# A change to a kernel

A Trainium2 kernel in Tile for eight cores. Each change is traced through the code before it is run; then its result is given, and at the end why.

## The inputs

From the reference program:

~~~python
D_MODEL = 1024
BATCH = 1
SEQ = 1024
DEPTH = 1
PLE_DIM = 256
EPS = 1e-6
NEG = -1e30
GDN_HEADS = 4
GDN_DK = 128
GDN_DV = 128
GDN_CONV = 4
GDN_CHUNK = 64
NSA_HEADS = 8
NSA_GROUPS = 2
NSA_HPG = NSA_HEADS // NSA_GROUPS
NSA_DK = 64
NSA_DV = 64
CMP_LEN = 32
CMP_STRIDE = 16
CMP_HIDDEN = 256
SEL_BLOCK = 64
SEL_TOPN = 16
SEL_QCHUNK = 64
WINDOW = 512
WIN_QBLOCK = 128
FORCED_SCORE = 1e9
D_FF = 2816
FFN_CONV = 3
IN_SPLITS = (
    GDN_HEADS * GDN_DK,
    GDN_HEADS * GDN_DK,
    GDN_HEADS * GDN_DV,
    GDN_HEADS * GDN_DV,
    GDN_HEADS,
    GDN_HEADS,
    NSA_HEADS * NSA_DK,
    NSA_GROUPS * NSA_DK,
    NSA_GROUPS * NSA_DV,
    NSA_GROUPS * NSA_DK,
    NSA_GROUPS * NSA_DV,
    NSA_GROUPS * NSA_DK,
    NSA_GROUPS * NSA_DV,
    NSA_HEADS * 3,
    2 * D_MODEL,
)
D_IN = sum(IN_SPLITS)
kernel_name = 'hybrid_gdn_nsa_convffn_layer'
~~~

The reference program's inputs, by name, type and shape, before any split over the cores:

~~~text
x: bfloat16 [1, 1024, 1024]
p: bfloat16 [1, 1, 1024, 256]
norm_mix_pre: bfloat16 [1, 1024]
w_in: bfloat16 [1, 1024, 5408]
conv_qkv: bfloat16 [1, 4, 1536]
a_log: bfloat16 [1, 4]
dt_bias: bfloat16 [1, 4]
gdn_norm: bfloat16 [1, 128]
cmp_pos_k: bfloat16 [1, 32, 64]
cmp_w1_k: bfloat16 [1, 2048, 256]
cmp_w2_k: bfloat16 [1, 256, 64]
cmp_pos_v: bfloat16 [1, 32, 64]
cmp_w1_v: bfloat16 [1, 2048, 256]
cmp_w2_v: bfloat16 [1, 256, 64]
w_a2d: bfloat16 [1, 512, 1024]
w_b2d: bfloat16 [1, 512, 1024]
w_o: bfloat16 [1, 1024, 1024]
norm_mix_post: bfloat16 [1, 1024]
norm_ffn_pre: bfloat16 [1, 1024]
w_up: bfloat16 [1, 1024, 5632]
conv_ffn: bfloat16 [1, 3, 5632]
conv_ffn_b: bfloat16 [1, 5632]
w_down: bfloat16 [1, 2816, 1024]
norm_ffn_post: bfloat16 [1, 1024]
w_ple: bfloat16 [1, 256, 1024]
w_ple_gate: bfloat16 [1, 1024, 1024]
norm_ple_post: bfloat16 [1, 1024]
~~~

## The kernel

This version passes the check below. Parts that the changes do not touch are left out, as marked.

~~~python
import numpy as np
import ml_dtypes
from concourse import mybir
import concourse.bass as bass
from concourse.libnrt import PhysicalAddress, get_dma_mask_from_physical, logical_to_physical_core_id
F32 = mybir.dt.float32
BF = mybir.dt.bfloat16
A = mybir.ActivationFunctionType
OP = mybir.AluOpType
AX = mybir.AxisListType.X
NEG = -1e30
EPS = 1e-6
O_QA, O_KA, O_VA, O_ZA, O_BA, O_AA, O_QB = 0, 512, 1024, 1536, 2048, 2052, 2056
O_KCM, O_VCM, O_KSL, O_VSL, O_KWI, O_VWI, O_GN, O_GM = 2568, 2696, 2824, 2952, 3080, 3208, 3336, 3360
DBG = None
def input_shard_spec():
    return {}
def _consts():
    bf = ml_dtypes.bfloat16
    p = np.arange(128)[:, None]
    f = np.arange(128)[None, :]
    parts = {}
# ... lines 23 to 65 left out
    aug = np.concatenate([qa, ka, ca], 2).astype(bf)
    return cb, off, cf, aug
def kernel(tc, ins, outs):
    nc = tc.nc
    V, S, G, T, SY = nc.vector, nc.scalar, nc.gpsimd, nc.tensor, nc.sync
# ... lines 71 to 80 left out
    ds = bass.ds
    def dbg(name, ap):
        if DBG is not None:
            DBG(nc, name, ap)
    import contextlib
    seg_es = [contextlib.ExitStack()]
    def seg(set_name):
        seg_es[0].close()
        seg_es[0] = contextlib.ExitStack()
        ld = S.preload_act_table_set(set_name)
        tc.keep_in_program_order(ld)
        seg_es[0].enter_context(tc.issue_after(ld.ins))
    SET_LE, SET_SILU, SET_GELU, SET_TANH = "natural_log_exp_and_others", "silu_and_others", "gelu_apprx_tanh_and_others", "exp_and_others"
    x = ins["x"][0]
    w_in = ins["w_in"][0]
    es = contextlib.ExitStack()
    outer = contextlib.ExitStack()
# ... lines 98 to 102 left out
    def wchunk(shape, pool=None):
        pool = pool or wp
        return pool.tile(shape, BF, tag="wc", name="wc")
    CB = cst.tile([128, cb.shape[1]], BF, name="CB")
    idt = cst.tile([128, 128], BF, name="idt")
    CF = cst.tile([128, 256], F32, name="CF")
    def C(k):
        o, n = off[k]
        return CB[:, o:o + n]
    ident = idt[:]
    def bc(ap, shape):
        return ap.to_broadcast(shape)
    rows0 = cst.tile([32, 128], BF, name="rows0")
    rows1 = cst.tile([64, 128], BF, name="rows1")
    V.memset(rows0[:], 0.0)
    V.memset(rows1[:], 0.0)
    ones_b = cst.tile([128, 128], BF, name="ones_b")
    V.memset(ones_b[:], 1.0)
    epsb = cst.tile([128, 4], F32, name="epsb")
# ... lines 122 to 126 left out
    pv = cst.tile([128, 128], F32, name="pv")
    cw0 = cst.tile([128, 88], F32, name="cw0")
    cw1 = cst.tile([128, 88], F32, name="cw1")
    zm = cst.tile([128, 9], F32, name="zm")
    V.memset(zm[:], 1.0)
    V.memset(zm[:, 0:1], 0.0)
    mhalf = cst.tile([128, 1], F32, name="mhalf")
    V.memset(mhalf[:], -0.5)
    hmask = cst.tile([128, 1], F32, name="hmask")
    V.tensor_copy(hmask[:], zm[:, ds(pid, 1)])
    hfm = cst.tile([128, 1], F32, name="hfm")
    V.tensor_copy(hfm[:], zm[:, ds(half, 1)])
    YAs = keep.tile([128, 10, 130], BF, name="YAs")
    YBs = keep.tile([64, 8, 130], BF, name="YBs")
    YAr = keep.tile([128, 8, 130], BF, name="YAr")
    YA = keep.tile([128, 4, 130], BF, name="YA")
    YB = keep.tile([128, 4, 130], BF, name="YB")
    gT = keep.tile([128, 16, 130], BF, name="gT")
    xres = keep.tile([128, 8, 130], BF, name="xres")
    pT = keep.tile([128, 2, 128], BF, name="pT")
# ... lines 147 to 151 left out
    def pbank(tag, shape=None, dt=F32, bufs=None):
        return ps.tile(shape or [128, 512], dt, tag=tag, bufs=bufs, name="ps_" + tag)
    def pj(shape=None, dt=F32):
        return pbank("pj", shape, dt, 2)
    def pg(shape=None, dt=F32):
        return pbank("pg", shape, dt, 3)
    def pn(shape=None, dt=F32):
        return pbank("pn", shape, dt, 3)
    def b2(name, shape=None):
        return sb.tile(shape or [128, 1024], BF, tag="b2", bufs=4, name=name)
    def g1(name, shape=None, tag="rot", bufs=3):
        return sb.tile(shape or [128, 4, 128], BF, tag=tag, bufs=bufs, name=name)
    def g2(name):
        return g1(name, tag=name, bufs=1)
    seg(SET_LE)
    xh4 = sb.tile([4, 1024], BF, name="xh4")
    SY.dma_start(out=xh4[:], in_=x[ds((half * 512 + 1020) % 1024, 4), :])
    SY.dma_start(out=idt[:], in_=cb_d[:, 0:128])
    row8 = lambda nm: ins[nm][0].rearrange("(k p) -> k p", p=128)
    S.dma_start(out=rows0[0:8, :], in_=row8("norm_mix_pre"))
    cq = ins["conv_qkv"][0]
    for i, o in ((0, 0), (1, 512), (2, 1024)):
        S.dma_start(out=rows0[8 + 4 * i:12 + 4 * i, :], in_=cq[:, ds(gh * 128 + o, 128)])
    xts = []
    for t in range(4):
        xt = sb.tile([128, 1024], BF, tag="b2", bufs=4, name="xt")
# ... lines 178 to 180 left out
    wch = wi.tile([128, 8, 4, 128], BF, name="wch")
    wn = wi.tile([128, 8, 512], BF, name="wn")
    wtn = wi.tile([128, 8, 140], BF, name="wtn")
    wba = wi.tile([128, 8, 2], BF, name="wba")
    xT = wi.tile([128, 8, 516], BF, name="xT")
    xTn = wi.tile([128, 8, 256], BF, name="xTn")
    def wload(eng, dst, start, n):
        eng.dma_start(out=dst, in_=wv[:, :, ds(start, n)])
    wload(SY, wch[:, :, 0, :], gh * 128 + O_KA, 128)
# ... lines 190 to 202 left out
    for r, nm in enumerate(["norm_mix_post", "norm_ffn_pre"]):
        SY.dma_start(out=rows1[8 * r:8 * r + 8, :], in_=row8(nm))
    SY.dma_start(out=rows1[32:33, :], in_=ins["gdn_norm"][:, :])
    adt = sb.tile([128, 2], BF, name="adt")
    SY.dma_start(out=adt[:, 0:1], in_=ins["a_log"][0:1, ds(gh, 1)].partition_broadcast(128).rearrange("p a b -> p (a b)"))
    SY.dma_start(out=adt[:, 1:2], in_=ins["dt_bias"][0:1, ds(gh, 1)].partition_broadcast(128).rearrange("p a b -> p (a b)"))
    SY.dma_start(out=CF[:], in_=cf_d[:, :])
    SY.dma_start(out=CB[:, 128:], in_=cb_d[:, 128:])
    QA = sb.tile([68, 1024], BF, name="QA")
    KS = sb.tile([68, 1024], BF, name="KS")
    KW = sb.tile([68, 1024], BF, name="KW")
    KC = sb.tile([68, 64], BF, name="KC")
    V.memset(KC[:], 0.0)
    av = aug_d[ds(pid, 1), :, :].rearrange("a r n -> (a r) n")
    SY.dma_start(out=QA[64:68, :], in_=av[:, 0:1024])
    SY.dma_start(out=KS[64:68, :], in_=av[:, 1024:2048])
    SY.dma_start(out=KW[64:68, :], in_=av[:, 1024:2048])
    SY.dma_start(out=KC[64:68, :], in_=av[:, 2048:2112])
    posr = sb.tile([32, 128], BF, name="posr")
    SY.dma_start(out=posr[0:16, :], in_=ins["cmp_pos_k"][0].rearrange("(c e) d -> c (e d)", e=2))
    SY.dma_start(out=posr[16:32, :], in_=ins["cmp_pos_v"][0].rearrange("(c e) d -> c (e d)", e=2))
    w2 = sb.tile([128, 2, 2, 64], BF, name="w2")
    SY.dma_start(out=w2[:, 0, :, :], in_=ins["cmp_w2_k"][0].rearrange("(h p) d -> p h d", p=128))
    SY.dma_start(out=w2[:, 1, :, :], in_=ins["cmp_w2_v"][0].rearrange("(h p) d -> p h d", p=128))
    EX = sb.tile([128, 792], BF, name="EX")
    gmw = []
    def gmload(c):
        wt = wchunk([128, 8, 512])
        if c >= 2:
            G.tensor_copy(wt[0:1, 0, 0:1], EX[0:1, 0:1])
        SY.dma_start(out=wt[:], in_=wv[:, :, O_GM + 512 * c:O_GM + 512 * c + 512])
        gmw.append(wt)
# ... lines 235 to 239 left out
    NW = lambda r, k: pv[:, 8 * r + k:8 * r + k + 1]
    ssx = sb.tile([128, 5], F32, name="ssx")
    rx = sb.tile([128, 5], F32, name="rx")
    def xrms(t, xt, n):
        junk = sb.tile([128, 1024], BF, tag="junk", bufs=1, name="junk")
        S.activation(junk[0:n], xt[:], A.Square, accum_out=ssx[0:n, t:t + 1])
        S.activation(rx[0:n, t:t + 1], ssx[0:n, t:t + 1], A.Ln, scale=1.0 / 1024, bias=epsb[0:n, 0:1])
        return S.activation(rx[0:n, t:t + 1], rx[0:n, t:t + 1], A.Exp, scale=-0.5)
    nw0 = bc(pv[:, 64:72].unsqueeze(2), [128, 8, 128])
    xrms(4, xh4, 4)
    xs = sb.tile([128, 1024], BF, tag="xs", bufs=2, name="xs")
# ... lines 251 to 257 left out
    for t in range(4):
        with contextlib.ExitStack() as order:
            if last is not None:
                order.enter_context(tc.issue_after(last.ins))
            last = xrms(t, xts[t], 128)
        dgx = sb.tile([128, 128], BF, tag="dgx", bufs=2, name="dgx")
# ... lines 264 to 276 left out
    xown = sb.tile([128, 1024], BF, tag="xs", bufs=2, name="xown")
    SY.dma_start(out=xown[:], in_=x[ds(blk * 128, 128), :])
    V.tensor_copy(xTn[:], xT[:, :, ds(quart * 256 + 4, 256)])
    def proj(i):
        p = pj()
        for k in range(8):
            T.matmul(p[:], lhsT=wch[:, k, i, :], rhs=xT[:, k, 4:516], start=(k == 0), stop=(k == 7))
        return p
    dg = sb.tile([128, 3, 4, 128], BF, name="dg")
    for i in range(3):
# ... lines 287 to 289 left out
    def gproj(i):
        raw = sb.tile([128, 515], BF, tag="raw", bufs=2, name="raw")
# ... lines 292 to 296 left out
        p = proj(i)
        V.tensor_copy(raw[:, 3:515], p[:])
        q = pg()
        for c in range(4):
            T.matmul(q[:], lhsT=dg[:, i, c, :], rhs=raw[:, c:c + 512], start=(c == 0), stop=(c == 3))
        S.activation(sil[:], q[:], A.Silu)
        return sil
    seg(SET_SILU)
    kT = gproj(0)
    VS = sb.tile([128, 8, 65], BF, name="VS")
    VW = sb.tile([128, 8, 65], BF, name="VW")
    G.memset(VS[:, :, 64:65], 1.0)
    G.memset(VW[:, :, 64:65], 1.0)
    ba = sb.tile([128, 4, 2], F32, name="ba")
    gtr = sb.tile([128, 8, 3], F32, name="gtr")
    pba = pj([128, 4, 2])
    for t in range(4):
        for k in range(8):
            T.matmul(pba[:, t, :], lhsT=xT[:, k, 4 + 128 * t:132 + 128 * t], rhs=wba[:, k, :], start=(k == 0), stop=(k == 7))
    V.tensor_copy(ba[:], pba[:])
    qT = gproj(1)
    vT = gproj(2)
    sz = g1("sz", [128, 512], "sz", 1)
    p = proj(3)
    S.activation(sz[:], p[:], A.Silu)
    seg(SET_LE)
    pt = pg([128, 64], BF)
    T.transpose(pt[:], rows1[:], ident[0:64, 0:64])
    V.tensor_copy(pv[:, 8:64], pt[:, 0:56])
    QX = sb.tile([64, 8, 256], BF, name="QX")
    EXr = wi.tile([128, 8, 792], BF, name="EXr")
    QR = wi.tile([64, 8, 256], BF, name="QR")
    for m in (2, 3, 0, 1):
        p = pj([128, 256])
        for k in range(8):
            T.matmul(p[:], lhsT=wn[:, k, 128 * m:128 * m + 128], rhs=xTn[:, k, :], start=(k == 0), stop=(k == 7))
        if m == 2:
            V.tensor_copy(EX[:, 0:256], p[:])
        elif m == 3:
            for q in range(2):
                for c2 in range(2):
                    V.tensor_copy(EX[64 * c2:64 * c2 + 64, 256 + 128 * q:384 + 128 * q], p[64 * q:64 * q + 64, :].rearrange("p (n c) -> p n c", c=2)[:, :, c2])
        else:
            for j in range(2):
                V.tensor_scalar(QX[:, 2 * m + j, :], p[64 * j:64 * j + 64, :], 0.125, None, op0=OP.mult)
    V.tensor_copy(QX[:, 4:8, :], QX[:, 0:4, :])
    p = pj([128, 2, 140])
    for t in range(2):
        for k in range(8):
            T.matmul(p[:, t, :], lhsT=xTn[:, k, 128 * t:128 * t + 128], rhs=wtn[:, k, :], start=(k == 0), stop=(k == 7))
    V.tensor_copy(EX[:, 512:768].rearrange("p (t f) -> p t f", t=2), p[:, :, 0:128])
    V.tensor_copy(EX[:, 768:792].rearrange("p (t f) -> p t f", t=2), p[:, :, 128:140])
    ALL = [list(range(8))]
    with tc.collective(replica_groups=ALL, shared_outs=[EXr[:], QR[:]], sems=2, stream="kv") as cc:
        r0, r1 = cc.sems
        i0 = cc.remote_dma_broadcast_einops(EXr[:], EX[:], remote_sem=r0, repeat="R p f -> S p R f")
        i1 = cc.remote_dma_broadcast_einops(QR[:], QX[:], remote_sem=r1, rearrange="R p S f -> S p R f")
        cc.wait_inc(r0, i0, acquire=[EXr[:]])
        cc.wait_inc(r1, i1, acquire=[QR[:]])
    w1c = []
    for q in range(2):
        wt = wchunk([128, 16, 256])
        G.tensor_copy(wt[0:1, 0, 0:1], EX[0:1, 0:1])
        SY.dma_start(out=wt[:], in_=ins[("cmp_w1_k", "cmp_w1_v")[q]][0].rearrange("(c p) h -> p c h", p=128))
        w1c.append(wt)
    for c in range(2, 4):
        gmload(c)
    xhal = sb.tile([16, 128], BF, name="xhal")
    SY.dma_start(out=xhal[:], in_=x[ds((blk * 128 + 1022) % 1024, 2), :].rearrange("r (k p) -> (r k) p", p=128))
    pown = sb.tile([128, 256], BF, name="pown")
    SY.dma_start(out=pown[:], in_=ins["p"][0, 0][ds(blk * 128, 128), :])
    crow0 = sb.tile([88, 128], BF, name="crow0")
    crow1 = sb.tile([88, 128], BF, name="crow1")
    cfr = ins["conv_ffn"][0]
    for r in range(2):
        SY.dma_start(out=crow0[44 * r:44 * r + 44, :], in_=cfr[r].rearrange("(i p) -> i p", p=128))
    SY.dma_start(out=crow1[0:44, :], in_=cfr[2].rearrange("(i p) -> i p", p=128))
    SY.dma_start(out=crow1[44:88, :], in_=ins["conv_ffn_b"][0].rearrange("(i p) -> i p", p=128))
    wab = []
    wt = wchunk([128, 4, 1024])
    SY.dma_start(out=wt[:], in_=ins["w_a2d"][0].rearrange("(k p) n -> p k n", p=128))
    wab.append(wt)
    wt = wchunk([128, 4, 1024])
    src = ins["w_b2d"][0].rearrange("(r i1 i0) n -> r i0 i1 n", r=8, i1=4)
    for r in range(8):
        SY.dma_start(out=wt[16 * r:16 * r + 16, :, :], in_=src[r])
    wab.append(wt)
    wo = []
    wo_v = ins["w_o"][0].rearrange("(k p) n -> p k n", p=128)
    for c in range(2):
        wt = wchunk([128, 8, 512])
        SY.dma_start(out=wt[:], in_=wo_v[:, :, 512 * c:512 * c + 512])
        wo.append(wt)
    xTo = sb.tile([128, 8, 130], BF, name="xTo")
    G.tensor_copy(xTo[:], xT[:, :, ds(gh * 128 + 2, 130)])
    for c0 in range(0, 16, 3):
        n = min(3, 16 - c0)
        p = pj([128, 3, 130])
        for ci in range(n):
            c = c0 + ci
            for k in range(8):
                T.matmul(p[:, ci, :], lhsT=gmw[c // 4][:, k, 128 * (c % 4):128 * (c % 4) + 128], rhs=xTo[:, k, :], start=(k == 0), stop=(k == 7))
        gx = sb.tile([128, 512], F32, tag="junk", bufs=1, name="gx")[:, 0:390].rearrange("p (a b) -> p a b", a=3)
        S.activation(gx[:, 0:n, :], p[:, 0:n, :], A.Exp, scale=-1.0)
        G.tensor_scalar(gx[:, 0:n, :], gx[:, 0:n, :], 3e38, None, op0=OP.min)
        S.activation(gx[:, 0:n, :], gx[:, 0:n, :], A.Ln, bias=one1)
        S.activation(gT[:, c0:c0 + n, :], gx[:, 0:n, :], A.Exp, scale=-1.0)
    pt = pj([128, 8, 128], BF)
    for k in range(8):
        T.transpose(pt[:, k, :], xown[:, 128 * k:128 * k + 128], ident)
    V.tensor_copy(xres[:, :, 2:130], pt[:])
    pt = pj([128, 2, 8], BF)
    T.transpose(pt[:].rearrange("p r k -> p (r k)"), xhal[:], ident[0:16, 0:16])
    V.tensor_scalar(xres[:, :, 0:2], pt[:].rearrange("p r k -> p k r"), hmask[:], None, op0=OP.mult)
    pt = pj([128, 2, 128], BF)
    for k in range(2):
        T.transpose(pt[:, k, :], pown[:, 128 * k:128 * k + 128], ident)
    V.tensor_copy(pT[:], pt[:])
    for cr, cw in ((crow0, cw0), (crow1, cw1)):
        pt = pj([128, 88], BF)
        T.transpose(pt[:], cr[:], ident[0:88, 0:88])
        V.tensor_copy(cw[:], pt[:])
    posT = sb.tile([128, 32], F32, name="posT")
    pp = pj([128, 32], BF)
    T.transpose(pp[:], posr[:], ident[0:32, 0:32])
    V.tensor_copy(posT[:], pp[:])
    hp = contextlib.ExitStack()
    hp.enter_context(tc.high_priority(offset=100000))
    NCH = 4
    sc = lambda n, k=NCH: sb.tile([128, k], F32, name=n)
    z2 = sb.tile([128, 2, NCH], F32, name="z2")
    adf = sc("adf", 2)
    V.tensor_copy(adf[:], adt[:])
    V.tensor_scalar(z2[:, 0, :], ba[:, :, 1], adf[:, 1:2], None, op0=OP.add)
    V.tensor_scalar(z2[:, 1, :], ba[:, :, 0], -1.0, None, op0=OP.mult)
    zr = sb.tile([128, 2, NCH], F32, name="zr")
    V.tensor_scalar(zr[:], z2[:], 0.0, None, op0=OP.max)
    za = sb.tile([128, 2, NCH], F32, name="za")
    V.scalar_tensor_tensor(za[:], z2[:], -1.0, z2[:], op0=OP.mult, op1=OP.min)
    S.activation(za[:], za[:], A.Exp)
    S.activation(za[:], za[:], A.Ln, bias=one1)
    V.tensor_add(za[:], za[:], zr[:])
    ea = sc("ea", 1)
    S.activation(ea[:], adf[:, 0:1], A.Exp)
    gg = sc("gg")
    V.tensor_scalar(gg[:], za[:, 0, :], ea[:, 0:1], -1.0, op0=OP.mult, op1=OP.mult)
    pgc = pg([128, 2, NCH])
    T.matmul(pgc[:, 0, :], lhsT=CF[:, 0:128], rhs=gg[:], start=True, stop=True)
    T.matmul(pgc[:, 1, :], lhsT=CF[:, 128:256], rhs=gg[:], start=True, stop=True)
    gc = sb.tile([128, 2, NCH], F32, name="gc")
    V.tensor_copy(gc[:], pgc[:])
    ssq = pg([128, 2, NCH])
    for i, src in ((0, kT), (1, qT)):
        sqt = g1("sqt", [128, 512])
        V.tensor_tensor(sqt[:], src[:], src[:], op=OP.mult)
        for n in range(NCH):
            T.matmul(ssq[:, i, n:n + 1], lhsT=sqt[:, 128 * n:128 * n + 128], rhs=ones_b[:, 0:1], start=True, stop=True)
    lr = sb.tile([128, 2, NCH], F32, name="lr")
    S.activation(lr[:], ssq[:], A.Ln, bias=eps1)
    q3 = sb.tile([128, 3, NCH], F32, name="q3")
    lrk = sc("lrk")
    V.tensor_scalar(lrk[:], lr[:, 0, :], -0.5, None, op0=OP.mult)
    V.tensor_sub(q3[:, 0, :], lrk[:], gc[:, 0, :])
    V.tensor_add(q3[:, 1, :], lrk[:], gc[:, 0, :])
    V.tensor_sub(q3[:, 1, :], q3[:, 1, :], za[:, 1, :])
    V.scalar_tensor_tensor(q3[:, 2, :], lr[:, 1, :], -0.5, gc[:, 0, :], op0=OP.mult, op1=OP.add)
    V.tensor_scalar(q3[:, 2, :], q3[:, 2, :], float(-0.5 * np.log(128.0)), None, op0=OP.add)
    sp = sb.tile([128, 3, 3, NCH], BF, name="sp")
    rem = sb.tile([128, 3, NCH], F32, name="rem")
    V.tensor_copy(sp[:, :, 0, :], q3[:])
    V.tensor_sub(rem[:], q3[:], sp[:, :, 0, :])
    V.tensor_copy(sp[:, :, 1, :], rem[:])
    V.tensor_sub(rem[:], rem[:], sp[:, :, 1, :])
    V.tensor_copy(sp[:, :, 2, :], rem[:])
    prow = pg([12, 3, 128], BF)
    for i in range(3):
        T.transpose(prow[:, i, :], sp[:, i, :, :].rearrange("p a b -> p (a b)"), ident)
    rws = sb.tile([12, 3, 128], BF, name="rws")
    V.tensor_copy(rws[:], prow[:])
    ex = sb.tile([128, 4, NCH], F32, name="ex")
    V.tensor_scalar(ex[:, 0, :], za[:, 1, :], -1.0, None, op0=OP.mult)
    V.tensor_copy(ex[:, 1, :], q3[:, 1, :])
    V.tensor_add(ex[:, 2, :], q3[:, 0, :], gc[:, 1, :])
    V.tensor_copy(ex[:, 3, :], gc[:, 1, :])
    S.activation(ex[:], ex[:], A.Exp)
    sel = C("sel").rearrange("p (n j) -> p n j", n=NCH)[0:12]
    LT, QKT, qd = g2("LT"), g2("QKT"), g2("qd")
    mask4 = lambda k: bc(C(k).unsqueeze(1), [128, 4, 128])
    def decay(row, mask):
        e = pg([128, 4, 128])
        for n in range(4):
            T.matmul(e[:, n, :], lhsT=rws[:, 0, :], rhs=sel[:, n, :], start=True, stop=False)
            T.matmul(e[:, n, :], lhsT=sel[:, n, :], rhs=rws[:, row, :], start=False, stop=False)
            T.matmul(e[:, n, :], lhsT=ident, rhs=C(mask), start=False, stop=True)
        E = g1("E")
        S.activation(E[:], e[:], A.Exp)
        return E
    E1 = decay(1, "LE")
    kk = pg([128, 4, 128])
    for n in range(4):
        kc_ = kT[:, 128 * n:128 * n + 128]
        T.matmul(kk[:, n, :], lhsT=kc_, rhs=kc_, start=True, stop=True)
    V.tensor_tensor(LT[:], kk[:], E1[:], op=OP.mult)
    TT = [None, None]
    TM = [None, None]
    identb = bc(ident.unsqueeze(1), [128, 2, 128])
    identb4 = bc(ident.unsqueeze(1), [128, 4, 128])
    hs = lambda tag: sb.tile([128, 2, 128], BF, tag=tag, name=tag, bufs=2)
# ... lines 505 to 514 left out
            tt = hs("tt%d" % b)
            if l == 0:
                V.tensor_tensor(tt[:], identb, m[:, 2 * b:2 * b + 2, :], op=OP.add)
                TT[b], TM[b] = tt, yn
                continue
            if l < 6:
                ptm = pg([128, 2, 128])
                for n in range(2):
                    T.matmul(ptm[:, n, :], lhsT=TT[b][:, n, :], rhs=yn[:, n, :], start=True, stop=True)
                tm = hs("tm%d" % b)
                S.copy(tm[:], ptm[:])
                TM[b] = tm
            ptt = pg([128, 2, 128])
            for n in range(2):
                T.matmul(ptt[:, n, :], lhsT=yn[:, n, :], rhs=TT[b][:, n, :], start=True, stop=True)
            if b == 0:
                S.copy(tt[:], ptt[:])
            else:
                V.tensor_copy(tt[:], ptt[:])
            TT[b] = tt
    TTn = lambda n: TT[n // 2][:, n % 2, :]
    hp.close()
    gsl = ds(grp * 4, 4)
    v2 = lambda ap: ap.rearrange("p (a b f) -> p a b f", a=2, b=2)
    w2_ = lambda ap: ap.rearrange("p (b a) f -> p a b f", a=2)
    V.tensor_copy(v2(KS[0:64, :]), w2_(EXr[0:64, gsl, 0:256]))
    V.tensor_copy(v2(QA[0:64, :]), w2_(QR[:, gsl, :]))
    V.tensor_copy(v2(KW[0:64, :]), w2_(EXr[64:128, gsl, 0:256]))
    for br, VV in ((0, VS), (1, VW)):
        for a in range(2):
            V.tensor_copy(VV[:, 4 * a:4 * a + 4, 0:64].rearrange("p (b c) f -> p b c f", b=2),
                          EXr[:, ds(grp * 4 + a, 2, step=2), 512:768].rearrange("p b (c f) -> p b c f", c=2)[:, :, :, 64 * br:64 * br + 64])
    gt12 = sb.tile([128, 8, 12], F32, name="gt12")
    for a in range(2):
        V.tensor_copy(gt12[:, 4 * a:4 * a + 4, :].rearrange("p (b c) f -> p b c f", b=2),
                      EXr[:, ds(grp * 4 + a, 2, step=2), 768:792].rearrange("p b (c f) -> p b c f", c=2))
    V.tensor_copy(gtr[:], gt12[:, :, ds((pid % 4) * 3, 3)])
    X1 = b2("X1", [128, 2, 64, 8])
    X2 = b2("X2", [128, 2, 64, 8])
    for X, po_ in ((X1, 0), (X2, 8)):
        for q in range(2):
            for a in range(2):
                G.tensor_tensor(X[:, q, 32 * a:32 * a + 32, :].rearrange("p (b n) c -> p b n c", b=2),
                                EXr[:, ds(grp * 4 + a, 2, step=2), 256 + 128 * q:384 + 128 * q].rearrange("p b (n c) -> p b n c", c=8),
                                bc(posT[:, 16 * q + po_:16 * q + po_ + 8].unsqueeze(1).unsqueeze(1), [128, 2, 16, 8]), op=OP.add)
    phs = pj([128, 4, 64])
    for q in range(2):
        for hd in range(2):
            for c in range(16):
                rhs = X1[:, q, 0:63, c] if c < 8 else X2[:, q, 1:64, c - 8]
                T.matmul(phs[:, 2 * q + hd, 0:63], lhsT=w1c[q][:, c, 128 * hd:128 * hd + 128], rhs=rhs, start=(c == 0), stop=(c == 15))
    hid = sb.tile([128, 4, 64], BF, name="hid")
    GC = 2.0 * 0.7978845608028654
    hx = sb.tile([128, 4, 64], F32, tag="tmp", name="hx", bufs=2)
    hu = sb.tile([128, 4, 64], F32, tag="tmp", name="hu", bufs=2)
    for sl in (slice(0, 4),):
        V.tensor_copy(hx[:, sl, 0:63], phs[:, :, 0:63])
        V.tensor_tensor(hu[:, sl, 0:63], hx[:, sl, 0:63], hx[:, sl, 0:63], op=OP.mult)
        V.tensor_scalar(hu[:, sl, 0:63], hu[:, sl, 0:63], 0.044715, 1.0, op0=OP.mult, op1=OP.add)
        V.tensor_tensor(hu[:, sl, 0:63], hu[:, sl, 0:63], hx[:, sl, 0:63], op=OP.mult)
        V.tensor_scalar(hu[:, sl, 0:63], hu[:, sl, 0:63], -50.0, None, op0=OP.max)
        S.activation(hu[:, sl, 0:63], hu[:, sl, 0:63], A.Exp, scale=-GC)
        S.activation(hu[:, sl, 0:63], hu[:, sl, 0:63], A.Ln, bias=one1)
        S.activation(hu[:, sl, 0:63], hu[:, sl, 0:63], A.Exp, scale=-1.0)
        V.tensor_tensor(hid[:, sl, 0:63], hu[:, sl, 0:63], hx[:, sl, 0:63], op=OP.mult)
    VC = sb.tile([64, 65], BF, name="VC")
    G.memset(VC[:], 0.0)
    pkc = pj([64, 2, 64])
    for hd in range(2):
        T.matmul(pkc[:, 0, 0:63], lhsT=w2[:, 0, hd, :], rhs=hid[:, hd, 0:63], start=(hd == 0), stop=(hd == 1))
    for hd in range(2):
        T.matmul(pkc[0:63, 1, :], lhsT=hid[:, 2 + hd, 0:63], rhs=w2[:, 1, hd, :], start=(hd == 0), stop=(hd == 1))
    V.tensor_copy(KC[0:64, 0:63], pkc[:, 0, 0:63])
    V.tensor_copy(VC[0:63, 0:64], pkc[0:63, 1, :])
    G.memset(VC[:, 64:65], 1.0)
    dbg("KC", KC[:]); dbg("VC", VC[:])
    mp = sb.tile([128, 3, 8, 2], F32, name="mp")
    V.memset(mp[:], -3e38)
    nm = sb.tile([128, 3, 8], BF, name="nm")
    mm = sb.tile([128, 3, 8], F32, name="mm")
    def negmax(br, g_):
        gs = slice(4 * g_, 4 * g_ + 4)
        V.tensor_tensor(mm[:, br, gs], mp[:, br, gs, 0], mp[:, br, gs, 1], op=OP.max)
        V.tensor_scalar(nm[:, br, gs], mm[:, br, gs], -1e29, -1.0, op0=OP.max, op1=OP.mult)
    def pass1(i):
        for br, K in ((1, KS), (2, KW)):
            k0 = 0 if br == 1 else max(0, i - 4)
            tiles = list(range(k0, i + 1))
            for s0 in range(0, len(tiles), 4):
                ts = tiles[s0:s0 + 4]
                p = pn()
                w = 128 * len(ts)
                masks = [(ts.index(i), "GT")] if i in ts else []
                if br == 2 and i - 4 in ts:
                    masks.append((ts.index(i - 4), "LE"))
                T.matmul(p[:, 0:w], lhsT=QA[:, 128 * i:128 * i + 128], rhs=K[:, 128 * ts[0]:128 * ts[0] + w], start=True, stop=not masks)
                for mi, (o, m) in enumerate(masks):
                    T.matmul(p[:, 128 * o:128 * o + 128], lhsT=ident, rhs=C(m), start=False, stop=mi == len(masks) - 1)
                V.reduce_max(mp[:, br, i, s0 // 4:s0 // 4 + 1], p[:, 0:w], axis=AX)
    gt = sb.tile([128, 8, 3], F32, name="gt")
    S.activation(gt[:], gtr[:], A.Exp, scale=-1.0)
    V.tensor_scalar(gt[:], gt[:], 1.0, None, op0=OP.add)
    for i in range(8):
        pass1(i)
        if i == 3:
            negmax(1, 0)
            negmax(2, 0)
    negmax(1, 1)
    negmax(2, 1)
    Wp, KTl, Vp = g2("Wp"), g2("KTl"), g2("Vp")
    pk = pg([128, 4, 128], BF)
    for n in range(4):
        T.transpose(pk[:, n, :], kT[:, 128 * n:128 * n + 128], ident)
    V.tensor_tensor(Wp[:], pk[:], bc(ex[:, 1, :].unsqueeze(2), [128, 4, 128]), op=OP.mult)
    V.tensor_tensor(KTl[:], pk[:], bc(ex[:, 2, :].unsqueeze(2), [128, 4, 128]), op=OP.mult)
    pk = pg([128, 4, 128], BF)
    for n in range(4):
        T.transpose(pk[:, n, :], vT[:, 128 * n:128 * n + 128], ident)
    V.tensor_tensor(Vp[:], pk[:], bc(ex[:, 0, :].unsqueeze(2), [128, 4, 128]), op=OP.mult)
    E2 = decay(2, "LT")
    kq = pg([128, 4, 128])
    for n in range(4):
        T.matmul(kq[:, n, :], lhsT=kT[:, 128 * n:128 * n + 128], rhs=qT[:, 128 * n:128 * n + 128], start=True, stop=True)
    V.tensor_tensor(QKT[:], kq[:], E2[:], op=OP.mult)
    e3 = pg([128, 4, 128])
    for n in range(4):
        T.matmul(e3[:, n, :], lhsT=sel[:, n, :], rhs=rws[:, 2, :], start=True, stop=True)
    E3 = g1("E3")
    S.activation(E3[:], e3[:], A.Exp)
    V.tensor_tensor(qd[:], qT[:].rearrange("p (n j) -> p n j", n=4), E3[:], op=OP.mult)
    Wc, WcT, U0, AT = g2("Wc"), g2("WcT"), g2("U0"), g1("AT", tag="LT", bufs=1)
    p1 = pg([128, 4, 128])
    for n in range(4):
        T.matmul(p1[:, n, :], lhsT=TTn(n), rhs=Wp[:, n, :], start=True, stop=True)
    S.copy(Wc[:], p1[:])
    p2 = pg([128, 4, 128])
    for n in range(4):
        T.matmul(p2[:, n, :], lhsT=TTn(n), rhs=Vp[:, n, :], start=True, stop=True)
    S.copy(U0[:], p2[:])
    p4 = pg([128, 4, 128])
    for n in range(4):
        T.matmul(p4[:, n, :], lhsT=Wc[:, n, :], rhs=KTl[:, n, :], start=True, stop=True)
    S.activation(AT[:], p4[:], A.Copy, scale=-1.0)
    p3 = pg([128, 4, 128])
    for n in range(4):
        T.matmul(p3[:, n, :], lhsT=Wp[:, n, :], rhs=TTn(n), start=True, stop=True)
    S.copy(WcT[:], p3[:])
    def scan(S0b, S0f, n_steps, tag):
        Sb = [S0b]
        f = S0f
        for n in range(n_steps):
            pS = pg([128, 128])
            zero = Sb[n] is None
            T.matmul(pS[:], lhsT=KTl[:, n, :], rhs=U0[:, n, :], start=True, stop=zero)
            if not zero:
                T.matmul(pS[:], lhsT=AT[:, n, :], rhs=Sb[n], start=False, stop=True)
            nb_ = sb.tile([128, 128], BF, name="Sb%s%d" % (tag, n))
            if zero:
                V.tensor_copy(nb_[:], pS[:])
            else:
                V.scalar_tensor_tensor(nb_[:], f, ex[:, 3, n:n + 1], pS[:], op0=OP.mult, op1=OP.add)
            Sb.append(nb_[:])
            if n < n_steps - 1:
                nf = sb.tile([128, 128], F32, tag="Sf", bufs=2, name="Sf")
                if zero:
                    V.tensor_copy(nf[:], pS[:])
                else:
                    V.scalar_tensor_tensor(nf[:], f, ex[:, 3, n:n + 1], pS[:], op0=OP.mult, op1=OP.add)
                f = nf[:]
        return Sb
    Sl = scan(None, None, 4, "l")
    Srv = b2("Srv", [128, 8, 128])
    with tc.collective(replica_groups=ALL, shared_outs=[Srv[:]], sems=1, stream="scan") as cc:
        (recv,) = cc.sems
        inc = cc.remote_dma_broadcast_einops(Srv[:], Sl[4], remote_sem=recv, repeat="R p f -> S p R f")
        cc.wait_inc(recv, inc, acquire=[Srv[:]])
    S0f = sb.tile([128, 128], F32, name="S0f")
    S0b = sb.tile([128, 128], BF, name="S0b")
    sidx = (pid + 7) % 8
    V.tensor_scalar(S0b[:], Srv[:, ds(sidx, 1), :].rearrange("p a b -> p (a b)"), hfm[:], None, op0=OP.mult)
    V.tensor_scalar(S0f[:], Srv[:, ds(sidx, 1), :].rearrange("p a b -> p (a b)"), hfm[:], None, op0=OP.mult)
    Sb = scan(S0b[:], S0f[:], 3, "g")
    U = g1("U")
    oT = g1("oT", [128, 512])
    osq = g1("osq", [128, 512])
    G.memset(YAs[:], 0.0)
    G.memset(YBs[:, 0, 0:2], 0.0)
    pu = pg([128, 4, 128])
    for n in range(4):
        T.matmul(pu[:, n, :], lhsT=WcT[:, n, :], rhs=Sb[n], start=True, stop=True)
    V.tensor_tensor(U[:], U0[:], pu[:], op=OP.subtract)
    po = pg([128, 4, 128])
    for n in range(4):
        T.matmul(po[:, n, :], lhsT=Sb[n], rhs=qd[:, n, :], start=True, stop=False)
        T.matmul(po[:, n, :], lhsT=U[:, n, :], rhs=QKT[:, n, :], start=False, stop=True)
    pof = po[:].rearrange("p a b -> p (a b)")
    S.activation(osq[:], pof, A.Square)
    pss = pg([128, 512])
    T.matmul(pss[:], lhsT=ones_b[:], rhs=osq[:], start=True, stop=True)
    rg = sb.tile([128, 512], F32, name="rg")
    S.activation(rg[:], pss[:], A.Ln, scale=1.0 / 128, bias=eps1)
    S.activation(rg[:], rg[:], A.Exp, scale=-0.5)
    V.scalar_tensor_tensor(oT[:], pof, pv[:, 40:41], sz[:], op0=OP.mult, op1=OP.mult)
    yat = g1("yat")
    V.tensor_tensor(yat[:], oT[:].rearrange("p (s f) -> p s f", s=4), rg[:].rearrange("p (s f) -> p s f", s=4), op=OP.mult)
# ... lines 720 to 724 left out
    acc = sb.tile([128, 8, 64], F32, name="acc")
    yb = sb.tile([128, 8, 64], BF, name="yb")
    den = sb.tile([128, 3, 8], F32, name="den")
    for g_ in range(2):
        for br in (1, 2, 0):
            K = (KC, KS, KW)[br]
            if br == 0 and g_ == 0:
                p = pn()
                T.matmul(p[:], lhsT=ident, rhs=C("mc"), start=True, stop=False)
                for i in range(8):
                    T.matmul(p[:, 64 * i:64 * i + 64], lhsT=QA[:, 128 * i:128 * i + 128], rhs=KC[:], start=False, stop=(i == 7))
                V.reduce_max(mp[:, 0, :, 0], p[:].rearrange("p (i n) -> p i n", n=64), axis=AX)
                negmax(0, 0)
                negmax(0, 1)
            dm = sb.tile([128, 4, 128], BF, tag="dm", name="dm", bufs=3)
# ... lines 740 to 742 left out
            if br == 0:
                p = pn([64, 512])
                T.matmul(p[:], lhsT=K[:], rhs=QA[:, 512 * g_:512 * g_ + 512], start=True, stop=False)
                T.matmul(p[:], lhsT=ident[0:64, 0:64], rhs=C("mct")[0:64, 512 * g_:512 * g_ + 512], start=False, stop=False)
                T.matmul(p[:], lhsT=ones_b[:, 0:64], rhs=dmf, start=False, stop=True)
                P = sb.tile([64, 512], BF, tag="PT", name="PC", bufs=6)
# ... lines 749 to 751 left out
            else:
# ... lines 753 to 760 left out
                for kt, lo, hi in spans:
                    w = 128 * (hi - lo + 1)
                    p = pn()
                    o = 128 * (lo - 4 * g_)
                    T.matmul(p[:, 0:w], lhsT=K[:, 128 * kt:128 * kt + 128], rhs=QA[:, 128 * lo:128 * lo + w], start=True, stop=False)
                    if lo == kt:
                        T.matmul(p[:, 0:128], lhsT=ident, rhs=C("LT"), start=False, stop=False)
# ... lines 768 to 770 left out
                    P = sb.tile([128, 512], BF, tag="PT", name="PT", bufs=6)
# ... lines 772 to 781 left out
            else:
                tmp = sb.tile([128, 4, 64], F32, tag="tmp", name="tmp", bufs=2)
# ... lines 784 to 797 left out
    dbg("YBs", YBs[:])
    with tc.collective(replica_groups=ALL, shared_outs=[YAr[:]], sems=1, stream="ya") as cc:
        (recv,) = cc.sems
        inc = cc.remote_dma_broadcast_einops(YAr[:], YAs[:, 0:8, :], remote_sem=recv, rearrange="R p S f -> S p R f")
# ... lines 802 to 804 left out
    groups = ((0, 3), (3, 3), (6, 2))
    for c0, n in groups:
        p = pn([128, 3, 130])
        for ci in range(n):
            for k in range(4):
                T.matmul(p[:, ci, :], lhsT=wab[0][:, k, 128 * (c0 + ci):128 * (c0 + ci) + 128], rhs=YA[:, k, :], start=(k == 0), stop=(k == 3))
        with tc.issue_after(yb_done.ins):
            V.tensor_tensor(gT[:, c0:c0 + n, :], gT[:, c0:c0 + n, :], p[:, 0:n, :], op=OP.mult)
    with tc.collective(replica_groups=ALL, shared_outs=[YB[:]], sems=1, stream="yb") as cc:
        (recv,) = cc.sems
        inc = cc.remote_dma_broadcast_einops(YB[:], YBs[:], remote_sem=recv, rearrange="R (a b) S f -> S (R b) a f", sizes={"a": 4, "b": 16})
# ... lines 816 to 822 left out
    nq = [0]
    def wchunk2(shape):
        i = nq[0]
        nq[0] += 1
        return wchunk(shape, wp if i < 2 else wq if i < 8 else wz if i < 9 else wp if i < 15 else wq)
    wuv = ins["w_up"][0].rearrange("(k p) (g n) -> p k g n", p=128, g=2)
    wup, wdn, wpg = [], [], []
    wdv = ins["w_down"][0].rearrange("(k p) n -> p k n", p=128)
    wpgv = ins["w_ple_gate"][0].rearrange("(k p) n -> p k n", p=128)
    def gate(wt, src):
        G.tensor_copy(wt, src.rearrange("p (a b) -> p a b", b=1))
    for q, kind in enumerate("uuuuuudduduuduuddggp"):
# ... lines 835 to 855 left out
        else:
            wpl = wchunk2([128, 2, 1024])
            SY.dma_start(out=wpl[:], in_=ins["w_ple"][0].rearrange("(k p) n -> p k n", p=128))
    w3r = pb.tile([128, 1024], BF, name="w3r")
    w4r = pb.tile([128, 1024], BF, name="w4r")
    for wr, nm in ((w3r, "norm_ffn_post"), (w4r, "norm_ple_post")):
        G.tensor_copy(wr[0:1, 0:2], YB[0:1, 0, 0:2])
        SY.dma_start(out=wr[:], in_=ins[nm][0:1, :].partition_broadcast(128).rearrange("p a b -> p (a b)"))
    mx = pb.tile([128, 8, 130], BF, name="mx")
    bank = lambda tag, shape, n: psb.tile(shape, F32, tag=tag, bufs=n, name="psb_" + tag)
    for c0, n in groups:
        p = bank("mm", [128, 3, 130], 3)
        for ci in range(n):
            for k in range(4):
                T.matmul(p[:, ci, :], lhsT=wab[1][:, k, 128 * (c0 + ci):128 * (c0 + ci) + 128], rhs=YB[:, k, :], start=(k == 0), stop=(k == 3))
        m = pb.tile([128, 3, 130], BF, tag="mxt", name="mxt", bufs=3)
        V.tensor_tensor(m[:, 0:n, :], gT[:, 8 + c0:8 + c0 + n, :], p[:, 0:n, :], op=OP.mult)
        V.tensor_tensor(mx[:, c0:c0 + n, :], gT[:, c0:c0 + n, :], m[:, 0:n, :], op=OP.add)
    dbg("mx", mx[:])
    def sumsq_rsqrt(sq, ncol, scale, name):
        p = bank("mm", [128, ncol], 3)
        for k in range(8):
            T.matmul(p[:], lhsT=ones_b[:], rhs=sq[:, k, :], start=(k == 0), stop=(k == 7))
        r = pb.tile([128, ncol], F32, name="r_" + name)
        S.activation(r[:], p[:], A.Ln, scale=scale, bias=eps1)
        rb = pb.tile([128, ncol], BF, name="rb_" + name)
        S.activation(rb[:], r[:], A.Exp, scale=-0.5)
        return rb
    wpb = bank("dn0", [128, 512], 1)
    def warm(rhs, n):
        for _ in range(n):
            T.matmul(wpb[:, 0:130], lhsT=ident[0:rhs.shape[0], :], rhs=rhs, start=True, stop=True)
    sq = pb.tile([128, 8, 130], BF, tag="sq", name="sq", bufs=2)
    mow = pb.tile([128, 8, 130], BF, name="mow")
    nwb = lambda r: bc(pv[:, 8 * r:8 * r + 8].unsqueeze(2), [128, 8, 130])
    for c0, n in groups:
        p = bank("up", [128, 3, 130], 3)
        for ci in range(n):
            c = c0 + ci
            for k in range(8):
                T.matmul(p[:, ci, :], lhsT=wo[c // 4][:, k, 128 * (c % 4):128 * (c % 4) + 128], rhs=mx[:, k, :], start=(k == 0), stop=(k == 7))
        S.activation(sq[:, c0:c0 + n, :], p[:, 0:n, :], A.Square)
        V.tensor_tensor(mow[:, c0:c0 + n, :], p[:, 0:n, :], nwb(1)[:, c0:c0 + n, :], op=OP.mult)
    r1 = sumsq_rsqrt(sq, 130, 1.0 / 1024, "mo")
    warm(sq[:, 7, :], 36)
    h1 = pb.tile([128, 8, 130], BF, name="h1")
    sq2 = pb.tile([128, 8, 130], BF, tag="sq", name="sq2", bufs=2)
    h1w = pb.tile([128, 8, 130], BF, name="h1w")
# ... lines 904 to 914 left out
    for q in range(2):
        sl = slice(4 * q, 4 * q + 4)
        with tc.issue_after(sq_done.ins):
            V.tensor_tensor(h1w[:, sl, :], h1[:, sl, :], nwb(2)[:, sl, :], op=OP.mult)
    hn = pb.tile([128, 8, 130], BF, name="hn")
# ... lines 920 to 923 left out
    ff = pb.tile([128, 22, 128], BF, name="ff")
    h1b = pb.tile([128, 8, 130], BF, tag="sq", name="h1b", bufs=2)
    h1t = pb.tile([128, 1024], BF, name="h1t")
    ptb = lambda: psb.tile([128, 8, 128], BF, tag="mm", bufs=3, name="ptb")
    pd = [bank("dn%d" % j, [128, 512], 1) for j in range(2)]
    for i in range(22):
        halves = []
        for gi in range(2):
# ... lines 932 to 935 left out
            t0 = pb.tile([128, 128], F32, tag="t0", name="t0", bufs=4)
            S.activation(t0[:], p[:, 2:130], A.Identity, scale=cw1[:, ch:ch + 1], bias=cw1[:, 44 + ch:45 + ch])
            t1 = pb.tile([128, 128], F32, tag="t1", name="t1", bufs=4)
            V.scalar_tensor_tensor(t1[:], p[:, 1:129], cw0[:, 44 + ch:45 + ch], t0[:], op0=OP.mult, op1=OP.add)
            t2 = pb.tile([128, 128], F32 if gi == 0 else BF, tag="t2%d" % gi, name="t2", bufs=4)
            V.scalar_tensor_tensor(t2[:], p[:, 0:128], cw0[:, ch:ch + 1], t1[:], op0=OP.mult, op1=OP.add)
            halves.append(t2)
        ge = pb.tile([128, 128], BF, tag="ge", name="ge", bufs=4)
# ... lines 944 to 955 left out
    NP = 4
    PW = 1024 // NP
# ... lines 958 to 967 left out
    jk = pb.tile([128, 8, 130], BF, tag="sq", name="jk", bufs=2)[:].rearrange("p a b -> p (a b)")
    ss = pb.tile([128, 4], F32, name="ss")
    rr = pb.tile([128, 4], F32, name="rr")
    def rsq(c, n, eps):
        G.tensor_scalar(rr[:, 3:4], ss[:, 0:1], eps, None, op0=OP.add)
        for k in range(1, n):
            G.tensor_tensor(rr[:, 3:4], rr[:, 3:4], ss[:, k:k + 1], op=OP.add)
        G.tensor_tensor(rr[:, c:c + 1], rr[:, 3:4], mhalf[:], op=OP.pow)
        return rr[:, c:c + 1]
    pw = pb.tile([128, 1024], F32, tag="pw", name="pw")
    for j in range(2):
# ... lines 979 to 984 left out
    h2b = pb.tile([128, 1024], BF, name="h2b")
    h2T = pb.tile([128, 8, 128], BF, name="h2T")
    pt2 = [psb.tile([128, 4, 128], BF, tag=tg, bufs=3, name="pt2") for tg in ("mm", "up")]
# ... lines 988 to 993 left out
    e = pb.tile([128, 8, 130], F32, tag="tmo", name="e")[:].rearrange("p a b -> p (a b)")
    th = pb.tile([128, 1024], F32, tag="pw", name="th")
# ... lines 996 to 1015 left out
    for k in range(128):
        me = k % 8
        if me:
            src, dst = logical_to_physical_core_id(k), logical_to_physical_core_id(k - me)
            route[k] = (PhysicalAddress.from_phys(dst), get_dma_mask_from_physical(src, dst))
    with tc.collective(replica_groups=ALL, shared_outs=[every[0][:], every[1][:]], sems=NP) as cc:
        for arm in tc.SwitchCoreId([mybir.EngineType.Pool], n=128):
            me = arm.logical % 8
# ... lines 1024 to 1039 left out
~~~

## The check

Each version is built for the chip and then run in the instruction-level simulator with its race detector on. The run must end, and the outputs must be finite and agree with the reference within bounds. A version can fail by a data race, a semaphore race, a deadlock, NaN or inf, wrong values, a read of memory that it has not written, or a refusal by the build. The simulator fills memory that was never written with NaN and refuses most reads of bytes that still belong to an earlier tile. Tile gives a tile its slot at its first write; tiles of one tag take their slots in the order in which the code first writes them, while other ready work may be reordered; a deadlock over slots is found when the kernel is built.

## Change 1, to the kernel above

~~~diff
--- before.py
+++ after.py
@@ -389,7 +389,7 @@
         wo.append(wt)
     xTo = sb.tile([128, 8, 130], BF, name="xTo")
     G.tensor_copy(xTo[:], xT[:, :, ds(gh * 128 + 2, 130)])
-    for c0 in range(0, 16, 3):
+    def gmix(c0):
         n = min(3, 16 - c0)
         p = pj([128, 3, 130])
         for ci in range(n):
@@ -401,6 +401,8 @@
         G.tensor_scalar(gx[:, 0:n, :], gx[:, 0:n, :], 3e38, None, op0=OP.min)
         S.activation(gx[:, 0:n, :], gx[:, 0:n, :], A.Ln, bias=one1)
         S.activation(gT[:, c0:c0 + n, :], gx[:, 0:n, :], A.Exp, scale=-1.0)
+    gmix(0)
+    gmix(3)
     pt = pj([128, 8, 128], BF)
     for k in range(8):
         T.transpose(pt[:, k, :], xown[:, 128 * k:128 * k + 128], ident)
@@ -607,15 +609,19 @@
                 masks = [(ts.index(i), "GT")] if i in ts else []
                 if br == 2 and i - 4 in ts:
                     masks.append((ts.index(i - 4), "LE"))
-                T.matmul(p[:, 0:w], lhsT=QA[:, 128 * i:128 * i + 128], rhs=K[:, 128 * ts[0]:128 * ts[0] + w], start=True, stop=not masks)
+                mi_ = T.matmul(p[:, 0:w], lhsT=QA[:, 128 * i:128 * i + 128], rhs=K[:, 128 * ts[0]:128 * ts[0] + w], start=True, stop=not masks)
                 for mi, (o, m) in enumerate(masks):
                     T.matmul(p[:, 128 * o:128 * o + 128], lhsT=ident, rhs=C(m), start=False, stop=mi == len(masks) - 1)
                 V.reduce_max(mp[:, br, i, s0 // 4:s0 // 4 + 1], p[:, 0:w], axis=AX)
+        return mi_
     gt = sb.tile([128, 8, 3], F32, name="gt")
     S.activation(gt[:], gtr[:], A.Exp, scale=-1.0)
     V.tensor_scalar(gt[:], gt[:], 1.0, None, op0=OP.add)
     for i in range(8):
-        pass1(i)
+        p1_last = pass1(i)
+    with tc.issue_after(p1_last.ins):
+        for c0 in range(6, 16, 3):
+            gmix(c0)
         if i == 3:
             negmax(1, 0)
             negmax(2, 0)
~~~

### Trace

1. Hunks in order.
 - Hunk 1 turns the gate loop `for c0 in range(0, 16, 3)` into `def gmix(c0)`. It touches tag `pj` (2 banks), tag `junk` (1 slot), `gmw`, `xTo` and `gT`.
 - Hunk 2 calls `gmix(0)` and `gmix(3)` at the old place.
 - Hunk 3 keeps the first matmul of each `pass1` group as `mi_` and returns the last one.
 - Hunk 4 stores it as `p1_last`, then opens `with tc.issue_after(p1_last.ins):` around the calls for c0 = 6, 9, 12, 15. The unchanged lines `if i == 3:`, `negmax(1, 0)`, `negmax(2, 0)` now follow that inserted block.

2. Does `gmix` still cover every chunk? The calls are c0 = 0, 3, then 6, 9, 12, 15, with n = 3, 3, 3, 3, 3, 1. That is chunks 0 to 15 of `gT`, each once. The first printed reader is `V.tensor_tensor(gT[:, c0:c0 + n, :], ...)` in the "ya" stage, later in the code, so Tile orders it after the `gT` writes. Coverage closes.

3. Do the moved reads outlive their buffers? `xTo` is a `sb` tile written by `G.tensor_copy(xTo[:], ...)` before either place. Call c0 = 6 reads chunks 6, 7 from `gmw[1]` and chunk 8 from `gmw[2]`; c0 = 15 reads `gmw[3]`. Those `wc` slots are released later than before. `w1c`, needed by `phs` before pass 1, is written ahead of `gmw[2]`. `wab` and `wo` are first read after the gate work in code order. The depth of `wp` is in lines left out, but no printed pass-1 instruction needs a `wc` tile written after `gmw[3]`, so no printed cycle arises.

4. Do the one-slot tag and the banks hold? `gx` takes `junk` and is finished by the last Exp of each call, so the next call waits only on the previous one. `p` takes a `pj` bank of 3·130·4 = 1560 bytes, under 2048, released after the first Exp. `pkc` and `phs` come earlier and are drained by `V.tensor_copy`. No cycle.

5. Is the ordering edge sound? For i = 7, br = 2, tiles are 3 to 7, in groups [3..6] and [7]. `mi_` is the first matmul of the second group. `issue_after` adds edges only on that matmul's engine, from later TensorE instructions to an earlier one. It points forward and cannot by itself close a loop. The inner name `mi` of the mask loop differs from `mi_`, so the return value survives.

6. Where does `if i == 3:` now belong? The `with` stands at four spaces, `for c0` at eight, `gmix(c0)` at twelve, and `if i == 3:` at eight. It is therefore the statement after the inner loop, inside the `with`, and outside `for i in range(8)`, whose body is only `p1_last = pass1(i)`. It runs once. The inner loop binds `c0`, so `i` still holds 7. The test 7 == 3 is false, and neither call is made.

7. Who else writes those elements? `nm` is `[128, 3, 8]`, and `V.memset(mp[:], -3e38)` fills `mp`, not `nm`. The remaining calls are `negmax(1, 1)` and `negmax(2, 1)`, writing columns 4:8 of branches 1 and 2, and `negmax(0, 0)`, `negmax(0, 1)`, writing branch 0. No printed line writes `nm[:, 1, 0:4]` or `nm[:, 2, 0:4]`.

8. Are they read? The attention loop starts with g_ = 0, br = 1 and allocates `dm`; the lines filling it (740 to 742) are left out. The printed `dmf` enters the score through `lhsT=ones_b[:, 0:64], rhs=dmf`, the shift by a per-query maximum. `nm` has no other printed use, and its four columns per g_ match `dm`'s `[128, 4, 128]`. So the shift for queries 0 to 511 in branches 1 and 2 takes the unwritten columns.

9. What do those bytes hold? `nm` has its own name as tag, with no earlier tile printed in that slot, so the fill is NaN. The all-ones matmul sums over partitions, so one NaN spoils a whole score column, and Exp of NaN stays NaN. `acc` and `yb` for g_ = 0 then carry NaN.

10. The moved gate work closes on every count. The two skipped `negmax` calls are certain on every schedule. The expected failure is NaN from never-written `nm` columns; a direct report of the unwritten read is the near alternative.

Verdict before the run: it produces NaN or inf (chance of passing: 3 in 100).

### Result

The version read memory that it had not written, or went out of bounds.

~~~text
concourse.bass_interp.WorkerFailure: Worker process crashed during simulation: 1 (exit code 1), 2 (exit code 1), 3 (exit code 1), 4 (exit code 1), 5 (exit code 1), 6 (exit code 1), 7 (exit code 1)
Worker 1 raised RuntimeError: Attempt to read data for sbuf tensor nm_1130 (id: 166) accessed memory that's uninitialized
(The other workers' errors are in this exception's `raised`, and on stderr.)
~~~

## Trying a fix

Steps 6 and 7 name it. Worker 1's message, sbuf tensor nm_1130 (id 166), is the tile `nm`, whose columns 0:4 of branches 1 and 2 stay unwritten. The repair returns `if i == 3:` and both `negmax` calls to the pass-1 loop.

~~~diff
--- before.py
+++ after.py
@@ -620,10 +620,10 @@
     for i in range(8):
         p1_last = pass1(i)
+        if i == 3:
+            negmax(1, 0)
+            negmax(2, 0)
     with tc.issue_after(p1_last.ins):
         for c0 in range(6, 16, 3):
             gmix(c0)
-        if i == 3:
-            negmax(1, 0)
-            negmax(2, 0)
     negmax(1, 1)
     negmax(2, 1)
~~~

After `pass1(3)` both calls again write the missing columns from finished `mp` entries, so `nm` is complete before its reader. The four gate calls stay behind pass 1 and cover chunks 6 to 15. The remaining risk is that later release of the `wc` slots or the `pj` banks could close a cycle through left-out lines. The printed order shows none, so a pass is likely. Chance of passing: 90 in 100.

The patched version passed the check.

The run confirms that restoring the two calls clears the fault; the patched version was not run on a chip. The patch cures it and gives up no part of the change. The forecast's "stay behind pass 1" is too strong: the edge starts at the first matmul of the last group, so it does not cover that group's mask matmul or its `reduce_max`. "Through left-out lines" was a guess at a risk, and no cycle appeared. The printed code shows no other place to mend.

## Why change 1 failed

The rule that decides the case comes from the check's description: a byte must be written before it is read. Before the change, `if i == 3:` directly followed `pass1(i)` in the loop body. A chip would likely be harmed too: if the lines left out fill `dm` from `nm`, the softmax shift of queries 0 to 511 in two branches would come from bytes that the kernel never wrote (not run).

The trace in hindsight. The trace's forecast was not right: NaN was forecast, but the run stopped at the read of `nm` itself. The cause was found, decided by steps 6 and 7. Step 10 is false in "The expected failure is NaN from never-written `nm` columns": the simulator refused the uninitialized read, which the step kept as "the near alternative". Step 1 is false in naming a "Hunk 4": the diff has three hunks, and the third holds both the `mi_` edit and the `p1_last` block; the verdict does not turn on it. Step 9's path to `acc` and `yb` was not reached. Step 8 rested on lines left out (740 to 742) for the reader of `nm`; the message confirms that `nm` is read. Step 3 left the depth of `wp` open; the patched version still has the moved gate calls after the pass-1 loop in the code and passes, which settles it for that version.

To carry over. When a block is inserted at a shallower indentation inside a loop, check which statement the following indented lines now belong to, and whether every part of a tile that they wrote still has a writer before its first read: here `nm` kept other writers, but none for columns 0:4 of branches 1 and 2.
